# A change to a kernel

A Trainium2 kernel in Tile for eight cores. Each change is traced through the code before it is run; then its result is given, and at the end why.

## The inputs

From the reference program:

~~~python
D_MODEL = 1024
BATCH = 1
SEQ = 256
DEPTH = 1
N_MIXERS = 2
ATT_HEADS = 8
ATT_HEAD_DIM = D_MODEL // ATT_HEADS
MOBA_BLOCK = 256
MOBA_TOPK = 3
MOBA_QUERY_CHUNK = 32
MLSTM_HEADS = 8
MLSTM_DV = D_MODEL // MLSTM_HEADS
MLSTM_DQK = MLSTM_DV // 2
MLSTM_CHUNK = 64
GATE_SOFTCAP = 15.0
D_FF = 4 * D_MODEL
RMS_EPS = 1e-6
N_ATTN_LAYERS = (DEPTH + N_MIXERS - 1) // N_MIXERS
N_MLSTM_LAYERS = DEPTH // N_MIXERS
kernel_name = "hybrid_moba_mlstm_sandwich_block"
_drawn_inputs = setup_float32
def setup_float32(seed: int = 0) -> dict:
    key = jax.random.key(0)
    ks = jax.random.split(key, 16)
    f32 = jnp.float32
    def dense(k, shape):
        return jax.random.normal(k, shape, f32) * shape[-2] ** -0.5
    def gain(k, shape):
        return 1.0 + 0.05 * jax.random.normal(k, shape, f32)
    H = MLSTM_HEADS
    mlstm_in = 2 * H * MLSTM_DQK + 2 * H * MLSTM_DV + 2 * H
    i_bias = 0.1 * jax.random.normal(ks[13], (N_MLSTM_LAYERS, H), f32)
    f_bias = 3.0 + 0.5 * jax.random.normal(ks[14], (N_MLSTM_LAYERS, H), f32)
    return {
        "x": jax.random.normal(ks[0], (BATCH, SEQ, D_MODEL), f32),
        "norm_mix_pre": gain(ks[1], (DEPTH, D_MODEL)),
        "norm_mix_post": gain(ks[2], (DEPTH, D_MODEL)),
        "norm_ffn_pre": gain(ks[3], (DEPTH, D_MODEL)),
        "norm_ffn_post": gain(ks[4], (DEPTH, D_MODEL)),
        "w_up": dense(ks[5], (DEPTH, D_MODEL, D_FF)),
        "w_down": dense(ks[6], (DEPTH, D_FF, D_MODEL)),
        "attn_w_qkv": dense(ks[7], (N_ATTN_LAYERS, D_MODEL, 3 * ATT_HEADS * ATT_HEAD_DIM)),
        "attn_w_o": dense(ks[8], (N_ATTN_LAYERS, ATT_HEADS * ATT_HEAD_DIM, D_MODEL)),
        "mlstm_w_in": dense(ks[9], (N_MLSTM_LAYERS, D_MODEL, mlstm_in)),
        "mlstm_b_gates": jnp.concatenate([i_bias, f_bias], axis=-1),
        "mlstm_norm_h": gain(ks[10], (N_MLSTM_LAYERS, H * MLSTM_DV)),
        "mlstm_w_out": dense(ks[11], (N_MLSTM_LAYERS, H * MLSTM_DV, D_MODEL)),
    }
def setup_float32(seed=0):
    import zlib
    import numpy as np
    out = dict(_drawn_inputs(seed))
    spreads = {}
    factors = {}
    for name, (base, spread) in spreads.items():
        noise = np.random.default_rng([zlib.crc32(name.encode()), seed]).standard_normal(out[name].shape)
        drawn = base * np.exp(spread * noise) if base else spread * noise
        out[name] = __import__('jax').numpy.asarray(drawn.astype(out[name].dtype))
    for name, factor in factors.items():
        out[name] = (out[name] * factor).astype(out[name].dtype)
    return out
def setup_inputs():
    return {k: jnp.asarray(v).astype(jnp.bfloat16) for k, v in setup_float32(0).items()}
~~~

## The kernel

This version passes the check below.

~~~python
import numpy as np
from concourse import bass, mybir
from concourse.kernels.custom_comms.operand import DstId, remote_transfer
from concourse.libnrt import PhysicalAddress
from concourse.replica_groups import get_dma_mask_from_physical, logical_to_physical_core_id
BF16 = mybir.dt.bfloat16
F32 = mybir.dt.float32
I32 = mybir.dt.int32
ALU = mybir.AluOpType
ACT = mybir.ActivationFunctionType
AX = mybir.AxisListType
ENG = mybir.EngineType
EPS = 1e-6
NEG = -1e30
GROUPS = [list(range(8))]
def input_shard_spec():
    every = ("core_a", "core_b", "hbm")
    return {
        "w_up": (None, None, every),
        "w_down": (None, every, None),
        "attn_w_o": (None, every, None),
    }
def share(mask, c):
    engines = [e for e in range(16) if mask >> e & 1]
    return sum(1 << e for e in engines[c::8])
def kernel(tc, ins, outs):
    nc = tc.nc
    x, out = ins["x"][0], outs[0][0]
    wqkv, wo = ins["attn_w_qkv"][0], ins["attn_w_o"][0]
    wup, wdown = ins["w_up"][0], ins["w_down"][0]
    slopes = nc.inline_tensor(
        np.exp2(-np.arange(1, 9)).astype(np.float32).reshape(8, 1), name="slopes"
    )
    with (
        tc.sbuf_pool(name="sb", bufs=1) as sb,
        tc.psum_pool(name="psa", bufs=4) as psa,
        tc.psum_pool(name="psb", bufs=3) as psb,
        tc.psum_pool(name="psw", bufs=1) as psw,
    ):
        u_all = [[sb.tile([128, 512], BF16, name=f"u_all{t}{d}") for d in range(2)] for t in range(2)]
        hT_all = [sb.tile([128, 8, 128], BF16, name=f"hT_all{t}") for t in range(2)]
        y_all = [[sb.tile([128, 512 if t == 0 or d == 0 else 256], BF16, name=f"y_all{t}{d}")
                  for d in range(2 + t)] for t in range(2)]
        out_all = [sb.tile([128, 1024], BF16, name=f"out_all{t}") for t in range(2)]
        warm = sb.tile([128, 512], BF16, name="warm")
        nc.vector.memset(warm[:], 0.0)
        with (
            tc.collective(
                replica_groups=GROUPS,
                sems=13,
                shared_outs=[t[:] for t in (*u_all[0], *u_all[1], *hT_all, *y_all[0], *y_all[1], *out_all)],
            ) as cc,
            tc.manual_schedule(engines={ENG.PE, ENG.Activation, ENG.DVE, ENG.SP}),
        ):
            x_sb = sb.tile([128, 2, 1024], BF16, name="x_sb")
            xr = x.rearrange("(tt p) d -> p tt d", p=128)
            wq_sb = [sb.tile([128, 8, 128], BF16, name=f"wq{j}") for j in range(3)]
            wq_r = wqkv.rearrange("(k p) (j c) -> p k j c", k=8, j=3)
            g1 = sb.tile([8, 128], BF16, name="g1")
            sl = sb.tile([128, 1], F32, name="sl")
            xo = [sb.tile([128, 128], BF16, name=f"xo{t}") for t in range(2)]
            wo_sb = sb.tile([128, 1024], BF16, name="wo_sb")
            wup_sb = sb.tile([128, 8, 512], BF16, name="wup_sb")
            wdn_sb = sb.tile([128, 4, 1024], BF16, name="wdn_sb")
            gains = [sb.tile([128, 128], BF16, name=n) for n in ("gpost", "gfpre", "gfpost")]
            gpost, gfpre, gfpost = gains
            nc.sync.dma_start(out=x_sb[:, :, :512], in_=xr[:, :, :512])
            nc.scalar.dma_start(out=g1[:], in_=ins["norm_mix_pre"][0].rearrange("(k p) -> k p", k=8))
            nc.scalar.dma_start(out=x_sb[:, :, 512:], in_=xr[:, :, 512:])
            nc.scalar.preload_act_table_set("natural_log_exp_and_others")
            pid = nc.sync.partition_id()
            for j in range(3):
                for hf in range(1 if j == 0 else 2):
                    ks = slice(0, 8) if j == 0 else slice(4 * hf, 4 * hf + 4)
                    nc.sync.dma_start(out=wq_sb[j][:, ks], in_=wq_r[:, ks, j, bass.ds(pid * 128, 128)])
                if j == 0:
                    nc.sync.dma_start(out=sl[:], in_=slopes[bass.ds(pid, 1), :].broadcast_to([128, 1]))
            nc.sync.dma_start(out=wo_sb[:], in_=wo)
            xo_r = x.rearrange("(u t) (e j) -> u e t j", u=2, e=8)
            for tt in range(2):
                nc.sync.dma_start(out=xo[tt][:], in_=xo_r[tt, :, bass.ds(pid * 16, 16), :])
            for g, name in zip(gains, ("norm_mix_post", "norm_ffn_pre", "norm_ffn_post")):
                nc.sync.dma_start(
                    out=g[:],
                    in_=ins[name][0:1, :].rearrange("o (e j) -> e o j", e=8).broadcast_to([8, 16, 128]))
            nc.sync.dma_start(out=wup_sb[:], in_=wup.rearrange("(k q) f -> q k f", q=128))
            wdn_r = wdown.rearrange("(p c) d -> p c d", c=4)
            wps = psw.tile([128, 512], F32, name="wps")
            def fill(n, cols=256):
                for _ in range(n):
                    nc.tensor.matmul(wps[:, :cols], warm[:, :128], warm[:, :cols], start=True, stop=True)
            dif = sb.tile([128, 128], F32, name="dif")
            nc.gpsimd.iota(dif[:], pattern=[[1, 128]], base=0, channel_multiplier=-1,
                           allow_small_or_imprecise_dtypes=True)
            ident = sb.tile([128, 128], BF16, name="ident")
            nc.vector.tensor_single_scalar(ident[:], dif[:], 0.0, ALU.is_equal)
            identf = sb.tile([128, 128], F32, name="identf")
            nc.vector.tensor_single_scalar(identf[:], dif[:], 0.0, ALU.is_equal)
            ones = sb.tile([128, 128], BF16, name="ones")
            nc.vector.memset(ones[:], 1.0)
            epsb = sb.tile([128, 1], F32, name="epsb")
            nc.vector.memset(epsb[:], EPS)
            dsc = sb.tile([128, 2, 256], F32, name="dsc")
            dist = sb.tile([128, 2, 256], BF16, name="dist")
            for tt in range(2):
                n = 128 * (tt + 1)
                nc.gpsimd.iota(dsc[:, tt, :n], pattern=[[1, n]], base=-128 * tt, channel_multiplier=-1,
                               allow_small_or_imprecise_dtypes=True)
                nc.gpsimd.affine_select(out=dist[:, tt, :n], in_=dsc[:, tt, :n], compare_op=ALU.is_ge, fill=NEG,
                                        base=128 * tt, pattern=[[-1, n]], channel_multiplier=1)
            dscT = sb.tile([128, 128], F32, name="dscT")
            distT = sb.tile([128, 2, 128], BF16, name="distT")
            nc.gpsimd.iota(dscT[:], pattern=[[-1, 128]], base=0, channel_multiplier=1,
                           allow_small_or_imprecise_dtypes=True)
            nc.gpsimd.affine_select(out=distT[:, 1], in_=dscT[:], compare_op=ALU.is_ge, fill=NEG,
                                    base=0, pattern=[[1, 128]], channel_multiplier=-1)
            nc.gpsimd.iota(distT[:, 0], pattern=[[-1, 128]], base=-128, channel_multiplier=1,
                           allow_small_or_imprecise_dtypes=True)
            dii = sb.tile([128, 128], I32, name="dii")
            nc.gpsimd.iota(dii[:], pattern=[[1, 128]], base=0, channel_multiplier=-1)
            bsum = sb.tile([128, 128], F32, name="bsum")
            dm15 = sb.tile([128, 128], I32, name="dm15")
            sel = sb.tile([128, 2, 32], BF16, name="sel")
            def rsqrt_mean(dst, src, scratch, bias=None):
                nc.scalar.activation(scratch, src, ACT.Ln, bias=epsb[:] if bias is None else bias,
                                     scale=1.0 / 1024)
                nc.scalar.activation(dst, scratch, ACT.Exp, scale=-0.5)
            fill(5, 512)
            ss = sb.tile([128, 4], F32, name="ss")
            junk = sb.tile([128, 2, 1024], BF16, name="junk")
            g1f = sb.tile([128, 8], F32, name="g1f")
            xTp = [sb.tile([128, 2, 256], BF16, name=f"xT{k}") for k in range(4)]
            xT = [xTp[k // 2][:, k % 2] for k in range(8)]
            xview = x_sb[:].rearrange("p t (k q) -> p t k q", k=8)
            pts = [psa.tile([128, 2, 256], F32, name="pt", tag="a") for _ in range(4)]
            pt7 = psb.tile([128, 256], F32, name="pt7", tag="b")
            gps = psb.tile([128, 8], F32, name="gps", tag="b")
            def transpose(ks):
                for k in ks:
                    for tt in range(2):
                        dst = pt7[:] if k == 7 else pts[k // 2][:, k % 2]
                        nc.tensor.matmul(dst[:, tt * 128:(tt + 1) * 128], xview[:, tt, k], ident[:],
                                         start=True, stop=True)
            def stat_act(tt, hf):
                nc.scalar.activation(junk[:, tt, 512 * hf:512 * hf + 512], x_sb[:, tt, 512 * hf:512 * hf + 512],
                                     ACT.Square, scale=1.0 / 32, accum_out=ss[:, 2 * tt:2 * tt + 1])
            def stat_dve(tt, hf):
                nc.vector.tensor_tensor_reduce(
                    junk[:, tt, 512 * hf:512 * hf + 512], x_sb[:, tt, 512 * hf:512 * hf + 512],
                    x_sb[:, tt, 512 * hf:512 * hf + 512], 1.0, 1024 * EPS, ALU.mult, ALU.add,
                    accum_out=ss[:, 2 * tt + 1:2 * tt + 2])
            def evac_act(k):
                nc.scalar.activation(xT[k], pts[k // 2][:, k % 2], ACT.Copy, scale=g1f[:, k:k + 1])
            def evac_dve(k):
                nc.vector.tensor_tensor(xTp[k // 2][:], pts[k // 2][:],
                                        g1f[:, k:k + 2].unsqueeze(2).broadcast_to([128, 2, 256]), ALU.mult)
            transpose(range(4))
            nc.tensor.matmul(gps[:], g1[:], ident[:8, :8], start=True, stop=True)
            transpose(range(4, 8))
            stat_act(1, 0)
            stat_dve(0, 0)
            nc.vector.tensor_copy(g1f[:], gps[:])
            evac_dve(0)
            evac_act(2)
            evac_act(3)
            stat_act(0, 1)
            stat_dve(1, 1)
            evac_dve(4)
            rstd = sb.tile([128, 4], F32, name="rstd")
            sident = sb.tile([128, 128], BF16, name="sident")
            for tt in range(2):
                nc.scalar.activation(rstd[:, 2 + tt:3 + tt], ss[:, 2 * tt + 1:2 * tt + 2], ACT.Ln,
                                     bias=ss[:, 2 * tt:2 * tt + 1], scale=1.0 / 1024)
            nc.scalar.activation(rstd[:, 0:2], rstd[:, 2:4], ACT.Exp, scale=-0.5)
            evac_act(6)
            nc.vector.tensor_scalar(xT[7], pt7[:], g1f[:, 7:8], None, ALU.mult)
            nc.vector.tensor_scalar(sident[:], ident[:], sl[:], None, ALU.mult)
            nc.vector.tensor_single_scalar(dm15[:], dii[:], 15, ALU.bitwise_and)
            nc.vector.tensor_single_scalar(bsum[:], dm15[:], 0, ALU.is_equal)
            nc.vector.memset(sel[:], 0.0)
            for j in range(2):
                nc.vector.tensor_single_scalar(
                    sel[:, j, 16 * j:16 * j + 16], dm15[:, 16 * j:16 * j + 16], 0, ALU.is_equal)
            qps = psb.tile([128, 256], F32, name="qps", tag="b")
            kps = psb.tile([128, 256], F32, name="kps", tag="b")
            rps = psb.tile([128, 256], F32, name="rps", tag="b")
            for i, k in enumerate((0, 1, 2, 3, 4, 5, 7, 6)):
                nc.tensor.matmul(qps[:], wq_sb[0][:, k], xT[k], start=i == 0, stop=i == 7)
                if i in (4, 5):
                    tt = i - 4
                    nc.tensor.matmul(rps[:, tt * 128:(tt + 1) * 128],
                                     rstd[:, tt:tt + 1].broadcast_to([128, 128]), identf[:],
                                     start=True, stop=True)
                elif i < 4:
                    fill(1)
            for k in range(8):
                nc.tensor.matmul(kps[:], wq_sb[1][:, k], xT[k], start=k == 0, stop=k == 7)
            rB = sb.tile([128, 256], F32, name="rB")
            nc.scalar.copy(rB[:], rps[:])
            qT = sb.tile([128, 256], BF16, name="qT")
            kT = sb.tile([128, 256], BF16, name="kT")
            v = sb.tile([128, 2, 128], BF16, name="v")
            nc.vector.scalar_tensor_tensor(qT[:], qps[:], 128.0 ** -0.5, rB[:], ALU.mult, ALU.mult)
            nc.vector.tensor_tensor(kT[:], kps[:], rB[:], ALU.mult)
            sc1 = psa.tile([128, 256], F32, name="sc1", tag="a")
            sc0 = psa.tile([128, 128], F32, name="sc0", tag="a")
            st1 = psa.tile([128, 2, 128], F32, name="st1", tag="a")
            st0 = psa.tile([128, 128], F32, name="st0", tag="a")
            nc.tensor.matmul(sc1[:], sident[:], dist[:, 1], start=True, stop=False)
            nc.tensor.matmul(sc0[:], sident[:], dist[:, 0, :128], start=True, stop=False)
            nc.tensor.matmul(st1[:], sident[:], distT[:], start=True, stop=False)
            nc.tensor.matmul(st0[:], sident[:], distT[:, 1], start=True, stop=False)
            vps = [psb.tile([128, 128], F32, name=f"vps{t}", tag="b") for t in range(2)]
            def value(tt, ks):
                for k in ks:
                    nc.tensor.matmul(vps[tt][:], xT[k][:, tt * 128:(tt + 1) * 128], wq_sb[2][:, k],
                                     start=k == 0, stop=k == 7)
            for tt in range(2):
                value(tt, range(4))
            nc.tensor.matmul(sc0[:], qT[:, :128], kT[:, :128], start=False, stop=True)
            nc.tensor.matmul(sc1[:], qT[:, 128:], kT[:], start=False, stop=True)
            nc.tensor.matmul(st0[:], kT[:, :128], qT[:, :128], start=False, stop=False)
            nc.tensor.matmul(st1[:, 0], kT[:, :128], qT[:, 128:], start=False, stop=False)
            nc.tensor.matmul(st1[:, 1], kT[:, 128:], qT[:, 128:], start=False, stop=False)
            value(0, range(4, 8))
            pT = sb.tile([128, 3, 128], BF16, name="pT")
            nmax = sb.tile([128, 2], BF16, name="nmax")
            for tt, sc in ((0, sc0), (1, sc1)):
                nc.vector.tensor_reduce(nmax[:, tt:tt + 1], sc[:], AX.X, ALU.max, negate=True)
            nm = [nmax[:, tt:tt + 1].broadcast_to([128, 128]) for tt in range(2)]
            nc.tensor.matmul(st0[:], nm[0], ident[:], start=False, stop=True)
            value(1, range(4, 8))
            nc.tensor.matmul(st1[:, 0], nm[1], ident[:], start=False, stop=False)
            nc.tensor.matmul(st1[:, 1], nm[1], ident[:], start=False, stop=True)
            nc.scalar.activation(pT[:, 0], st0[:], ACT.Exp)
            nc.scalar.activation(pT[:, 1:3], st1[:], ACT.Exp)
            for tt in range(2):
                nc.vector.tensor_scalar(v[:, tt], vps[tt][:], rstd[:, tt:tt + 1], None, ALU.mult)
            rl = sb.tile([128, 2], F32, name="rl")
            oT = sb.tile([128, 256], BF16, name="oT")
            uo = [[sb.tile([128, 512], BF16, name=f"uo{t}{d}") for d in range(2)] for t in range(2)]
            lps = psb.tile([128, 2], F32, name="lps", tag="b")
            for tt in range(2):
                ops = psb.tile([128, 128], F32, name=f"ops{tt}", tag="b")
                for sc in range(tt + 1):
                    nc.tensor.matmul(ops[:], v[:, sc], pT[:, tt + sc], start=sc == 0, stop=sc == tt)
                for sc in range(tt + 1):
                    nc.tensor.matmul(lps[:, tt:tt + 1], pT[:, tt + sc], ones[:, 0:1],
                                     start=sc == 0, stop=sc == tt)
                nc.vector.tensor_copy(oT[:, tt * 128:(tt + 1) * 128], ops[:])
                nc.vector.reciprocal(rl[:, tt:tt + 1], lps[:, tt:tt + 1])
            for tt in range(2):
                for dd in range(2):
                    yps = psa.tile([128, 512], F32, name="yps", tag="a")
                    nc.tensor.matmul(yps[:], oT[:, tt * 128:(tt + 1) * 128], wo_sb[:, dd * 512:(dd + 1) * 512],
                                     start=True, stop=True)
                    if dd == 1:
                        nc.vector.tensor_scalar(uo[tt][dd][:], yps[:], rl[:, tt:tt + 1], None, ALU.mult)
                    else:
                        nc.scalar.activation(uo[tt][dd][:], yps[:], ACT.Copy, scale=rl[:, tt:tt + 1])
                    s = 2 * tt + dd
                    inc = cc.remote_dma_broadcast_einops(
                        u_all[tt][dd][:], uo[tt][dd][:], remote_sem=cc.sems[s],
                        rearrange="R (S p) d -> S (R p) d")
                    cc.wait_inc(cc.sems[s], inc, acquire=[u_all[tt][dd][:]])
            fill(6)
            nc.vector.tensor_copy(wdn_sb[0:1, 0, 0:1], uo[1][1][0:1, 0:1])
            nc.sync.dma_start(out=wdn_sb[:, 0:2], in_=wdn_r[:, 0:2])
            gpf = sb.tile([128, 128], BF16, name="gpf")
            nc.vector.tensor_tensor(gpf[:], gpost[:], gfpre[:], ALU.mult)
            xg = [sb.tile([128, 128], BF16, name=f"xg{t}") for t in range(2)]
            tp = [psb.tile([128, 128], F32, name=f"tp{t}", tag="b") for t in range(2)]
            tot = psb.tile([128, 2], F32, name="tot", tag="b")
            for tt in range(2):
                nc.vector.tensor_tensor(xg[tt][:], xo[tt][:], gfpre[:], ALU.mult)
            st = sb.tile([128, 4], F32, name="st")
            jk = sb.tile([128, 128], BF16, name="jk")
            rr = sb.tile([128, 2, 2], F32, name="rr")
            ups, ug, d1 = {}, {}, {}
            hT = [sb.tile([128, 128], BF16, name=f"hT{t}") for t in range(2)]
            def rank_sum(name, parts):
                total = psa.tile([128, 128], F32, name=name, tag="a")
                for dd, gs in ((0, (0, 1)), (1, (2,)), (1, (3,))) if len(parts) == 3 else ((0, (0, 1)), (1, (2, 3))):
                    for j in range(2):
                        for g in gs:
                            if len(parts) == 3 and dd == 1:
                                part, col = parts[1 + g % 2], 128 * j
                            else:
                                part, col = parts[dd], 128 * (2 * (g % 2) + j)
                            nc.tensor.matmul(total[32 * g:32 * g + 32], sel[:, j], part[:, col:col + 128],
                                             start=j == 0, stop=j == 1)
                return total
            def project(tt):
                ups[tt] = rank_sum(f"ups{tt}", u_all[tt])
                nc.tensor.matmul(tp[tt][:], xg[tt][:], ident[:], start=True, stop=False)
                nc.scalar.activation(jk[:], ups[tt][:], ACT.Square, accum_out=st[:, tt:tt + 1])
                ug[tt] = sb.tile([128, 128], BF16, name=f"ug{tt}")
                nc.vector.tensor_tensor(ug[tt][:], ups[tt][:], gpf[:], ALU.mult)
            def rms(tt):
                nc.tensor.matmul(tot[:, tt:tt + 1], bsum[:], st[:, tt:tt + 1], start=True, stop=True)
                rsqrt_mean(rr[:, tt, 0:1], tot[:, tt:tt + 1], rr[:, tt, 1:2])
                d1[tt] = sb.tile([128, 128], BF16, name=f"d1{tt}")
                nc.vector.tensor_scalar(d1[tt][:], ident[:], rr[:, tt, 0:1], None, ALU.mult)
            def gather(tt):
                nc.tensor.matmul(tp[tt][:], ug[tt][:], d1[tt][:], start=False, stop=True)
                nc.scalar.copy(hT[tt][:], tp[tt][:])
                inc = cc.remote_dma_broadcast_einops(
                    hT_all[tt][:], hT[tt][:], remote_sem=cc.sems[4 + tt], repeat="R p f -> S p R f")
                cc.wait_inc(cc.sems[4 + tt], inc, acquire=[hT_all[tt][:]])
            h = [sb.tile([128, 128], F32, name=f"h{t}") for t in range(2)]
            e3 = sb.tile([128, 2, 2], F32, name="e3")
            def residual(tt):
                ug2 = sb.tile([128, 128], F32, name=f"ugp{tt}")
                nc.vector.tensor_tensor(ug2[:], ups[tt][:], gpost[:], ALU.mult)
                nc.vector.scalar_tensor_tensor(h[tt][:], ug2[:], rr[:, tt, 0:1], xo[tt][:], ALU.mult, ALU.add)
            project(0)
            fill(3)
            rms(0)
            project(1)
            fill(4)
            gather(0)
            fill(2)
            residual(0)
            rms(1)
            fill(6)
            gather(1)
            residual(1)
            nc.scalar.copy(wdn_sb[0:1, 2, 0:1], hT[1][0:1, 0:1])
            nc.sync.dma_start(out=wdn_sb[:, 2:4], in_=wdn_r[:, 2:4])
            fill(2)
            for tt in range(2):
                nc.scalar.activation(jk[:], h[tt][:], ACT.Square, accum_out=st[:, 2 + tt:3 + tt])
            y = [[sb.tile([128, 512], BF16, name=f"y{t}{d}") for d in range(2)] for t in range(2)]
            wv = wup_sb[:].rearrange("p k (q c) -> p k c q", c=4)
            aT = [sb.tile([128, 4, 128], BF16, name=f"aT{t}") for t in range(2)]
            for tt in range(2):
                for c in range(4):
                    aps = psb.tile([128, 128], F32, name="aps", tag="b")
                    for e in range(8):
                        nc.tensor.matmul(aps[:], wv[:, e, c], hT_all[tt][:, :, 16 * e:16 * e + 16],
                                         start=e == 0, stop=e == 7)
                    r = sb.tile([128, 128], F32, name=f"r{tt}{c}")
                    nc.scalar.activation(r[:], aps[:], ACT.Relu)
                    nc.vector.tensor_tensor(aT[tt][:, c], r[:], r[:], ALU.mult)
                if tt == 0:
                    toth = psb.tile([128, 2], F32, name="toth", tag="b")
                    nc.tensor.matmul(toth[:], bsum[:], st[:, 2:4], start=True, stop=True)
                    nc.vector.tensor_scalar(e3[:, 0], toth[:], 1.0 / 1024, EPS, ALU.mult, ALU.add)
                    nc.vector.scalar_tensor_tensor(e3[:, 1], e3[:, 0], EPS, e3[:, 0], ALU.mult, ALU.mult)
            for tt in range(2):
                for dd in range(2):
                    for e in range(2):
                        yps = psa.tile([128, 256], F32, name="yps", tag="a")
                        col = dd * 512 + e * 256
                        for c in range(4):
                            nc.tensor.matmul(yps[:], aT[tt][:, c], wdn_sb[:, c, col:col + 256],
                                             start=c == 0, stop=c == 3)
                        if e == 0:
                            nc.vector.tensor_copy(y[tt][dd][:, :256], yps[:])
                        else:
                            nc.scalar.copy(y[tt][dd][:, 256:], yps[:])
                    pieces = ((0, 256), (256, 512)) if (tt, dd) == (1, 1) else ((0, 512),)
                    for i, (lo, hi) in enumerate(pieces):
                        s = 6 + 2 * tt + dd + i
                        inc = cc.remote_dma_broadcast_einops(
                            y_all[tt][dd + i][:], y[tt][dd][:, lo:hi], remote_sem=cc.sems[s],
                            rearrange="R (S p) d -> S (R p) d")
                        cc.wait_inc(cc.sems[s], inc, acquire=[y_all[tt][dd + i][:]])
            s3 = sb.tile([128, 2, 4], F32, name="s3")
            o = [sb.tile([128, 128], BF16, name=f"o{t}") for t in range(2)]
            for tt in range(2):
                zps = rank_sum("zps", y_all[tt])
                nc.scalar.activation(jk[:], zps[:], ACT.Square, accum_out=s3[:, tt, 0:1])
                zg = sb.tile([128, 128], F32, name=f"zg{tt}")
                nc.vector.tensor_tensor(zg[:], zps[:], gfpost[:], ALU.mult)
                tot3 = psb.tile([128, 1], F32, name="tot3", tag="b")
                nc.tensor.matmul(tot3[:], bsum[:], s3[:, tt, 0:1], start=True, stop=True)
                rsqrt_mean(s3[:, tt, 2:3], tot3[:], s3[:, tt, 3:4], bias=e3[:, 1, tt:tt + 1])
                nc.vector.scalar_tensor_tensor(o[tt][:], zg[:], s3[:, tt, 2:3], h[tt][:], ALU.mult, ALU.add)
                for arm in tc.SwitchCoreId([ENG.Pool], n=128):
                    first = arm.logical - arm.logical % 8
                    phys = [logical_to_physical_core_id(first + r, node_id_4=0, trn_type="TRN2")
                            for r in range(8)]
                    root = PhysicalAddress.from_phys(phys[0])
                    masks = [get_dma_mask_from_physical(q, phys[0]) for q in phys]
                    r = arm.logical % 8
                    cc.remote_dma_fused([
                        remote_transfer(
                            dst_ids=[DstId(rid=root.rid, pnc=root.pnc)], dma_engine_mask=share(masks[r], e),
                            remote_sem=cc.sems[11 + tt].sem,
                            src=o[tt][16 * e:16 * e + 16],
                            dst=out_all[tt][16 * r:16 * r + 16, 128 * e:128 * e + 128])
                        for e in range(8)])
                    if r == 0:
                        cc.wait_inc(cc.sems[11 + tt], sum(m.bit_count() for m in masks), acquire=[out_all[tt][:]])
            with tc.If(pid == 0):
                for tt in range(2):
                    nc.sync.dma_start(out=out[128 * tt:128 * tt + 128], in_=out_all[tt][:])
~~~

## The check

Each version is built for the chip and then run in the instruction-level simulator with its race detector on. The run must end, and the outputs must be finite and agree with the reference within bounds. A version can fail by a data race, a semaphore race, a deadlock, NaN or inf, wrong values, a read of memory that it has not written, or a refusal by the build. The simulator fills memory that was never written with NaN and refuses most reads of bytes that still belong to an earlier tile. Tile gives a tile its slot at its first write; tiles of one tag take their slots in the order in which the code first writes them, while other ready work may be reordered; a deadlock over slots is found when the kernel is built. The race detector takes semaphore waits and drains, with what follows from them, as order. Queue order serves between TensorE's matmuls and transposes, except in the row-tile case below; on another engine it does not order a compute instruction's write after an earlier compute instruction's read, whatever the distance. It also counts as data races, when nothing orders them, two engines on one PSUM bank and 32-partition quadrant, reads included; two matmuls from different row tiles of one tiling mode into one bank and quadrant; and two Pool instructions in which different Q7 cores both read or both write the same 16 partitions, the cores being counted from each operand's start partition. A wait on an engine's compute instruction covers its earlier compute instructions. Most reads of SBUF or PSUM bytes last written under another tensor's name are refused, padding included.

## Change 1, to the kernel above

~~~diff
--- before.py
+++ after.py
@@ -122,9 +122,7 @@
             dm15 = sb.tile([128, 128], I32, name="dm15")
             sel = sb.tile([128, 2, 32], BF16, name="sel")
             def rsqrt_mean(dst, src, scratch, bias=None):
-                nc.scalar.activation(scratch, src, ACT.Ln, bias=epsb[:] if bias is None else bias,
-                                     scale=1.0 / 1024)
-                nc.scalar.activation(dst, scratch, ACT.Exp, scale=-0.5)
+                nc.gpsimd.tensor_scalar(dst, src, epsb[:] if bias is None else bias, -0.5, ALU.add, ALU.pow)
             fill(5, 512)
             ss = sb.tile([128, 4], F32, name="ss")
             junk = sb.tile([128, 2, 1024], BF16, name="junk")
@@ -176,7 +174,7 @@
             nc.vector.tensor_scalar(xT[7], pt7[:], g1f[:, 7:8], None, ALU.mult)
             nc.vector.tensor_scalar(sident[:], ident[:], sl[:], None, ALU.mult)
             nc.vector.tensor_single_scalar(dm15[:], dii[:], 15, ALU.bitwise_and)
-            nc.vector.tensor_single_scalar(bsum[:], dm15[:], 0, ALU.is_equal)
+            nc.vector.tensor_scalar(bsum[:], dm15[:], 0, 1.0 / 1024, ALU.is_equal, ALU.mult)
             nc.vector.memset(sel[:], 0.0)
             for j in range(2):
                 nc.vector.tensor_single_scalar(
@@ -345,7 +343,7 @@
                 if tt == 0:
                     toth = psb.tile([128, 2], F32, name="toth", tag="b")
                     nc.tensor.matmul(toth[:], bsum[:], st[:, 2:4], start=True, stop=True)
-                    nc.vector.tensor_scalar(e3[:, 0], toth[:], 1.0 / 1024, EPS, ALU.mult, ALU.add)
+                    nc.vector.tensor_single_scalar(e3[:, 0], toth[:], EPS, ALU.add)
                     nc.vector.scalar_tensor_tensor(e3[:, 1], e3[:, 0], EPS, e3[:, 0], ALU.mult, ALU.mult)
             for tt in range(2):
                 for dd in range(2):
~~~

### Trace

1. The diff, hunk by hunk.
 - `rsqrt_mean`: two ScalarE activations (Ln with scale 1/1024, then Exp with scale -0.5) become one `nc.gpsimd.tensor_scalar(dst, src, bias, -0.5, ALU.add, ALU.pow)`. It touches `rr[:, tt, 0:1]` with source `tot[:, tt:tt+1]`, and `s3[:, tt, 2:3]` with source `tot3[:]`. The parameter `scratch` is no longer used.
 - `bsum`: from 0/1 to 0 or 1/1024, F32 [128,128], read from the I32 tile `dm15`, on VectorE.
 - `e3[:, 0]`: the 1/1024 factor is dropped and only EPS is added, from `toth` in PSUM, on VectorE.

2. Scale of the statistics. Is 1/1024 applied exactly once everywhere? `bsum` is read by three matmuls: `tot`, `toth` and `tot3`. For `tot`, the old value was exp(-0.5·ln(sum/1024 + eps)); the new one is (sum/1024 + eps)^-0.5, which is equal. For `toth`, the old value was sum/1024 + EPS and the new one is the same. For `tot3`, the bias is `e3[:, 1, tt:tt+1]`, still EPS·(mean+EPS)², added to sum/1024. The number 1/1024 is a power of two, so it is exact. The first `rstd` computation uses its own Ln/Exp with its own scale and does not pass through `bsum`. The arithmetic agrees.

3. The new `bsum` instruction. Its input is I32 [128,128] in SBUF, its output F32; `is_equal` with 0 gives 1.0 or 0.0, then the multiply by 1/1024. `dm15` is written by `nc.vector.tensor_single_scalar(dm15[:], dii[:], 15, ALU.bitwise_and)` one line earlier. VectorE computes in fp32 and values 0 to 15 convert exactly. Both ops here are arithmetic, so no raw-bit mode mixes in. The readers are unchanged in name and shape.

4. The new `e3` line is a VectorE read of PSUM with one tensor input and an immediate, output F32 in SBUF. `toth` is one bank of tag "b" and has the same single reader as before, so bank order is kept.

5. Operands of the new Pool instruction. Who allocates `src`? `tot = psb.tile([128, 2], F32, name="tot", tag="b")`, and `psb` is `tc.psum_pool(name="psb", bufs=3)`. The first call, in `rms(0)`, passes `tot[:, 0:1]`, [128,1] in PSUM, as the input of `nc.gpsimd.tensor_scalar`. Could an SBUF copy stand between? The call reads `rsqrt_mean(rr[:, tt, 0:1], tot[:, tt:tt + 1], rr[:, tt, 1:2])`, and the helper hands `src` straight to the instruction. The other call passes `tot3[:]`, from `psb` as well. So all four traced instances (tt = 0, 1 at two call sites) read PSUM from Pool.

6. Is that legal? The Trainium skill's PSUM page states that GpSimd has no PSUM read or write port and that an instruction of that engine with a PSUM operand fails the back end's verifier. The engine is written out as `nc.gpsimd`, so no choice by the scheduler can move it to VectorE; only `nc.any` work is routed. The instruction is refused when the kernel is built.

7. Remaining places. Would the Pool form otherwise be ordered? Pool is absent from `manual_schedule(engines={ENG.PE, ENG.Activation, ENG.DVE, ENG.SP})`, so the scheduler may place its instructions among iotas and transfers; semaphores are generated from tile accesses. `rr[:, tt, 0:1]` is read by VectorE in `d1[tt]` and in `residual`, and `s3[:, tt, 2:3]` by VectorE in `o[tt]`; both are tracked reads of written bytes. Each partition is handled by its own core, so no cross-core read arises.

8. Unwritten memory. `rr[:, tt, 1:2]` and `s3[:, tt, 3:4]` lose their only writer, the removed Ln activation. The remaining reads of `rr` use index 0, and those of `s3` use columns 0 and 2. No read of the unwritten columns remains.

9. Slot release. The tag "b" tile `tot` would now be released after a Pool read rather than a ScalarE read; the order of first writes (`tp0`, `tot`, `tp1` around `project` and `rms`) is the same, so no new slot cycle is formed.

10. Weighing. The scaling is consistent and the data flow complete. The one fault is certain on every schedule and is met before any simulation: a Pool instruction with its input in PSUM. The forecast is a refusal by the build at the new `tensor_scalar` in `rsqrt_mean`, first reached through `rms(0)`.

Verdict before the run: the build refuses it (chance of passing: 3 in 100).

### Result

The version was refused by the build.

~~~text
AssertionError: tensor_scalar on nc.gpsimd: op0=add and op1=pow must each be one of bypass, add, subtract, mult, max, min, is_equal, is_gt, is_ge, is_le, is_lt, the Pool engine's TENSOR_SCALAR op set (neuron-cc: NCC_IXCG966 "Instruction engine check failed (Pool)"; a bit-vector op pair is a Vector-engine-only form there, NCC_IBIR766). not_equal and the bit-vector ops run on nc.vector.tensor_scalar; divide, pow, mod and abs_max on neither engine's tensor_scalar
~~~

## Why change 1 failed

Another version passed the same check. Against the failing version:

~~~diff
--- before.py
+++ after.py
@@ -100,6 +100,8 @@
             nc.vector.memset(ones[:], 1.0)
             epsb = sb.tile([128, 1], F32, name="epsb")
             nc.vector.memset(epsb[:], EPS)
+            mhalf = sb.tile([128, 1], F32, name="mhalf")
+            nc.vector.memset(mhalf[:], -0.5)
             dsc = sb.tile([128, 2, 256], F32, name="dsc")
             dist = sb.tile([128, 2, 256], BF16, name="dist")
             for tt in range(2):
@@ -122,7 +124,8 @@
             dm15 = sb.tile([128, 128], I32, name="dm15")
             sel = sb.tile([128, 2, 32], BF16, name="sel")
             def rsqrt_mean(dst, src, scratch, bias=None):
-                nc.gpsimd.tensor_scalar(dst, src, epsb[:] if bias is None else bias, -0.5, ALU.add, ALU.pow)
+                nc.vector.tensor_tensor(scratch, src, epsb[:] if bias is None else bias, ALU.add)
+                nc.gpsimd.tensor_tensor(dst, scratch, mhalf[:], ALU.pow)
             fill(5, 512)
             ss = sb.tile([128, 4], F32, name="ss")
             junk = sb.tile([128, 2, 1024], BF16, name="junk")
~~~

The message is about the operation. The change writes `nc.gpsimd.tensor_scalar(dst, src, epsb[:] if bias is None else bias, -0.5, ALU.add, ALU.pow)`. By the message, each op of a Pool `tensor_scalar` must be one of eleven listed ones; `add` is among them and `pow` is not, and `pow` is refused in VectorE's `tensor_scalar` too. The rule that decides the case comes from the message. The build stops at this assertion, whatever the values or the schedule.

The instruction has a second fault that the message does not mention. Its `src` is `tot[:, tt:tt + 1]` or `tot3[:]`, both from `psb`, a PSUM pool. The Trainium skill's PSUM page gives GpSimd no access to PSUM and says the verifier refuses such an operand. No run shows that refusal here: the op check spoke first.

The repair splits the line. `nc.vector.tensor_tensor(scratch, src, ...)` does the add on VectorE, reading PSUM into the SBUF `scratch`. `nc.gpsimd.tensor_tensor(dst, scratch, mhalf[:], ALU.pow)` raises to the power on Pool, with SBUF operands only and the exponent in the new tile `mhalf`, filled with -0.5. Both faults are cured, not hidden: the power moves to a form that the build accepted, and Pool no longer meets PSUM.

On a chip. The build refuses this version, so no program exists and nothing reaches a chip.

The trace in hindsight. The refusal was forecast at the right instruction but by a cause other than the reported one: steps 5 and 6 rest on the PSUM operand, while the message rejects `pow`. Step 10 is false in "The one fault is certain on every schedule": there are two, the op `ALU.pow` and the PSUM source, and the op is reported first. Step 2 took the power as computable and checked only its value; no step asked whether Pool's `tensor_scalar` has that op. Step 5's "all four traced instances" recounts to four: two call sites, tt = 0 and 1. In the passing version Pool reads no PSUM; VectorE reads it instead. The result leaves the ordering and slot remarks of steps 7 and 9 untested for this version.

To carry over. When an instruction moves to `nc.gpsimd`, check each op against what that engine's form of the instruction accepts, as well as the memory of each operand; finding one illegal operand does not finish the check.
